# A change to a kernel

A Trainium2 kernel in Tile. Each change is traced through the code before it is run; then its result is given, and at the end why.

## The inputs

From the reference program:

~~~python
D_MODEL = 1024
BATCH = 1
SEQ = 2048
DEPTH = 1
DEC_BATCH = 1
DEC_SEQ = 64
PAST_LEN = 1024
CHUNK = 64
MIX_WIDTH = D_MODEL
HG_WIDTH = MIX_WIDTH // 2
RG_WIDTH = MIX_WIDTH - HG_WIDTH
HG_HEAD_DIM = 128
HG_HEADS = HG_WIDTH // HG_HEAD_DIM
RG_BLOCKS = 8
RG_BLOCK_DIM = RG_WIDTH // RG_BLOCKS
CONV_WIDTH = 4
RG_C = 8.0
D_FF = 4 * D_MODEL
N_MOD = 6
EPS = 1e-6
IN_WIDTH = 4 * HG_WIDTH + 2 * RG_WIDTH
kernel_name = "hymba_hgrn2_rglru_streaming_step"
_drawn_inputs = setup_inputs
def setup_inputs(seed: int = 0) -> dict:
    key = jax.random.key(seed)
    ks = jax.random.split(key, 32)
    nrm = lambda k, shape, s: jax.random.normal(k, shape, jnp.float32) * s
    a_c = jax.random.uniform(ks[0], (DEPTH, RG_WIDTH), jnp.float32, 0.9, 0.999)
    a0 = a_c ** (1.0 / RG_C)
    rg_lambda = jnp.log(a0) - jnp.log1p(-a0)
    return {
        "x_prompt": nrm(ks[1], (BATCH, SEQ, D_MODEL), 1.0),
        "x_sample": nrm(ks[2], (DEC_BATCH, DEC_SEQ, D_MODEL), 1.0),
        "c_prompt": nrm(ks[3], (BATCH, D_MODEL), 1.0),
        "c_sample": nrm(ks[4], (DEC_BATCH, D_MODEL), 1.0),
        "state_hgrn": nrm(ks[5], (DEPTH, DEC_BATCH, HG_HEADS, HG_HEAD_DIM, HG_HEAD_DIM), 0.3),
        "state_rglru": nrm(ks[6], (DEPTH, DEC_BATCH, RG_WIDTH), 0.5),
        "cache_conv": nrm(ks[7], (DEPTH, DEC_BATCH, CONV_WIDTH - 1, RG_WIDTH), 1.0),
        "hg_lb_logits": nrm(ks[8], (DEPTH + 1, HG_WIDTH), 0.5),
        "w_ada": nrm(ks[9], (DEPTH, D_MODEL, N_MOD * D_MODEL), D_MODEL ** -0.5),
        "b_ada": nrm(ks[10], (DEPTH, N_MOD * D_MODEL), 0.02),
        "w_in": nrm(ks[11], (DEPTH, D_MODEL, IN_WIDTH), D_MODEL ** -0.5),
        "hg_norm_gain": 1.0 + nrm(ks[12], (DEPTH, HG_WIDTH), 0.02),
        "conv_w": nrm(ks[13], (DEPTH, CONV_WIDTH, RG_WIDTH), CONV_WIDTH ** -0.5),
        "conv_b": nrm(ks[14], (DEPTH, RG_WIDTH), 0.02),
        "rg_wa": nrm(ks[15], (DEPTH, RG_BLOCKS, RG_BLOCK_DIM, RG_BLOCK_DIM), RG_BLOCK_DIM ** -0.5),
        "rg_ba": nrm(ks[16], (DEPTH, RG_WIDTH), 0.02),
        "rg_wx": nrm(ks[17], (DEPTH, RG_BLOCKS, RG_BLOCK_DIM, RG_BLOCK_DIM), RG_BLOCK_DIM ** -0.5),
        "rg_bx": nrm(ks[18], (DEPTH, RG_WIDTH), 0.02),
        "rg_lambda": rg_lambda,
        "w_out": nrm(ks[19], (DEPTH, MIX_WIDTH, D_MODEL), MIX_WIDTH ** -0.5),
        "w_up": nrm(ks[20], (DEPTH, D_MODEL, D_FF), D_MODEL ** -0.5),
        "w_down": nrm(ks[21], (DEPTH, D_FF, D_MODEL), D_FF ** -0.5),
        "final_gain": 1.0 + nrm(ks[22], (D_MODEL,), 0.02),
    }
def setup_inputs(seed=0):
    import zlib
    import numpy as np
    out = dict(_drawn_inputs(seed))
    spreads = {}
    factors = {'state_hgrn': 6.96,
     'hg_norm_gain': 25.142,
     'rg_ba': 8.0,
     'rg_bx': 8.0,
     'final_gain': 7.604,
     'cache_conv': 3.128}
    for name, (base, spread) in spreads.items():
        noise = np.random.default_rng([zlib.crc32(name.encode()), seed]).standard_normal(out[name].shape)
        drawn = base * np.exp(spread * noise) if base else spread * noise
        out[name] = __import__('jax').numpy.asarray(drawn.astype(out[name].dtype))
    for name, factor in factors.items():
        out[name] = (out[name] * factor).astype(out[name].dtype)
    return out
~~~

## The kernel

This version passes the check below. Parts that the changes do not touch are left out, as marked.

~~~python
from contextlib import ExitStack, contextmanager
import numpy as np
import concourse.bass as bass
import concourse.tile as tile
from concourse import mybir
from concourse._compat import with_exitstack
F32 = mybir.dt.float32
F32R = mybir.dt.float32r
I32 = mybir.dt.int32
U8 = mybir.dt.uint8
AF = mybir.ActivationFunctionType
ALU = mybir.AluOpType
AX = mybir.AxisListType
PSUM = bass.MemoryType.PSUM
DRAM = bass.MemoryType.DRAM
P = 128
D = 1024
KD = 8
DFF = 4096
NH = 4
BLK = 512
LS = 64
EPS = 1e-6
ADA = [20.5, 21.1, 18.0]
AFIN = [25.5, 26.1, 20.0]
PARTS = [0, 1, 2, 4, 3, 5]
SH1, SC1, G1, SC2, SH2, G2 = range(6)
CFG = dict(hd=2, w=6, raw=3, gr='G', f0='GGGGG', blk=32, proj='GG', proj0='GV', vo0='GG', vo='VV', up='VV', down='VV')
KX = ["u0", "w0", "w1", "u1", "w2", "w3", "u2", "u3", "w4", "u4", "w5", "u5", "u6", "u7"]
KA = [17.5, 21.7, 26.5, 31, 35.3, 39.6, 43.9, 48.2]
KW = [19.6, 22, 24.3, 26.6, 33.5, 38]
KID = [1, 0, 4, 2, 5, 6, 7, 3]
RANK = dict(p0=10, p1=12, iv=11.9, og=20, rgi=18, rgs=21.55, p2=20, p3=22, gr=24, o3=11.1, o0=7, o1=7.1, o2=11.2, os=7.4, c0=5, c1=4.0, c2=7, c3=8, cs=9, O=64)
RANKL = dict(p0=5.7, p1=8.0, iv=11.9, og=20, rgi=18, rgs=21.55, p2=21.05, p3=22, gr=24, o3=11.1, o0=7, o1=7.1, o2=8.28, os=6.3, c0=9, c1=8.0, c2=7, c3=8, cs=9, O=64)
RANK0 = dict(p0=6, p1=6.1, iv=11.9, og=16, rgi=18, rgs=21.05, p2=20, p3=26.0, gr=24, o3=14.4, o0=7, o1=7.1, o2=7.2, os=7.4, c0=7.0, c1=6, c2=12.46, c3=7.45, cs=9, O=60)
GELU_C = 1.0 / 0.044715
GELU_K = 2.0 * 0.7978845608028654 * 0.044715
def consts():
    ident = np.eye(P, dtype=np.float32)
    masks = np.zeros((P, 7, 64), np.float32)
    s = np.arange(P)[:, None]
    j = np.arange(64)[None, :]
    for l in range(7):
        hs = 1 << l
        masks[:, l] = s // hs == 2 * (j // hs)
    return ident, masks
IN_UNIT = list(range(24))
# ... lines 48 to 73 left out
    def cols(w, n):
        return w.reshape(KD, P, -1, n).transpose(2, 1, 0, 3)
# ... lines 76 to 105 left out
def hymba_step(ctx: ExitStack, tc: tile.TileContext, i: dict, o: dict):
    nc = tc.nc
    V, S, G, T, Q = nc.vector, nc.scalar, nc.gpsimd, nc.tensor, nc.sync
    SEQ = i["x_prompt"].shape[1]
    NB = SEQ // BLK
# ... lines 111 to 113 left out
    w_up, w_down = i["w_up"], i["w_down"]
    EG = dict(G=G, V=V)[CFG["gr"]]
    EP = [dict(G=G, V=V)[x] for x in CFG["proj"]]
    EP0 = [dict(G=G, V=V)[x] for x in CFG["proj0"]]
    EU = [dict(G=G, V=V)[x] for x in CFG["up"]]
    EV = [dict(G=G, V=V)[x] for x in CFG["vo"]]
    EV0 = [dict(G=G, V=V)[x] for x in CFG["vo0"]]
    ED = [dict(G=G, V=V)[x] for x in CFG["down"]]
    def pool(name, bufs, **k):
        return ctx.enter_context(tc.tile_pool(name=name, bufs=bufs, **k))
# ... lines 124 to 128 left out
    vop = pool("vop", 7)
    hdp = pool("hdp", CFG["hd"])
    xap = pool("xap", 2)
    rowp = pool("rowp", 2)
# ... lines 133 to 138 left out
    x2d = dr.tile([SEQ + LS, D], F32, name="x2d")
    gscr = dr.tile([4, D], F32, name="gscr")
    with tc.high_priority(offset=tc.cur_priority + 1000):
        cols = cst.tile([P, P], F32, name="cols")
        Q.dma_start(cols, i["small"])
        ident = cst.tile([P, P], F32, name="ident")
        Q.dma_start(ident, i["ident"])
        ones = cst.tile([P, 1], F32, name="ones")
        G.memset(ones, 1.0)
        silc = cst.tile([P, 2, KD], F32, name="silc")
        sg = cst.tile([P, 2 * KD], F32, name="silc_sg")
# ... lines 150 to 153 left out
    masks = cst.tile([P, 7, 64], U8, name="masks")
    lbt = cst.tile([P, 6, 4], F32, name="lbt")
    lb, omlb, momlb = lbt[:, 0], lbt[:, 1], lbt[:, 2]
    spt = cst.tile([P, 6, 4], F32, name="spt")
# ... lines 158 to 172 left out
        V.tensor_tensor(z, lam, w, op=ALU.min)
        S.activation(z, z, AF.Exp)
        V.tensor_scalar_max(sp8, w, 0.0)
        V.tensor_scalar(w, z, 2.0, None, op0=ALU.add)
# ... lines 177 to 185 left out
        V.tensor_scalar(sp8, sp8, 8.0, None, op0=ALU.mult)
        V.tensor_scalar(msp8, sp8, -1.0, None, op0=ALU.mult)
    def load_small():
        mraw = xap.tile([P, 7, 64], F32, tag="xa", name="mraw")
        Q.dma_start(mraw, i["masks"])
        G.tensor_copy(masks, mraw)
    Sst = cst.tile([P, NH, P], F32, name="Sst")
    carry = cst.tile([P, 4, 3], F32, name="carry")
    hcol = cst.tile([P, 4], F32, name="hcol")
    hcol_s = cst.tile([P, 4], F32, name="hcol_s")
    carry_s = cst.tile([P, 4, 3], F32, name="carry_s")
    modc = cst.tile([P, 6, 2, KD], F32, name="modc")
    def split_raw(raw, eng):
        wt = wp.tile([P, 2, 1024], F32R, tag="w", name="wt")
        S.copy(wt[:, 0], raw)
        eng.tensor_tensor(wt[:, 1], raw, wt[:, 0].bitcast(F32), op=ALU.subtract)
        return wt
    def load_raw(src, pool_=None, tag="raw", after=None):
        raw = (pool_ or rawp).tile([P, 1024], F32, tag=tag, name="raw")
        d = Q.dma_start(raw, src)
        if after is not None:
            gate(d, after)
        return raw
    kept = {}
    def keep(key):
        kept[key] = dr.tile([P, 2, 1024], F32, name="kept_" + "".join(map(str, key)))
        return kept[key]
    def load_kept(key):
        wt = wp.tile([P, 2, 1024], F32R, tag="w", name="wt")
        G.dma_start(wt, kept[key])
        return wt
    def unit(wmat, u, nco, eng, key=None, b=0):
        if key is not None and b:
            wt = load_kept((key, u))
        else:
            wt = split_raw(load_raw(wmat[u]), eng)
            if key is not None:
                (G if eng is G else Q).dma_start(keep((key, u)), wt.bitcast(F32))
        return wt.rearrange("p a (k c) -> p a k c", c=nco)
    acc0 = []
    HL = ((0, 0), (0, 1), (1, 0))
    def ada_sum(acc, raw, which, k0, n):
        for k in range(n):
            ck = silc[:, which, k0 + k:k0 + k + 1]
            if k0 + k < 2:
                V.tensor_scalar(acc[:, k % 2], raw[:, k], ck, None, op0=ALU.mult)
            else:
                V.scalar_tensor_tensor(acc[:, k % 2], raw[:, k], ck, acc[:, k % 2], op0=ALU.mult, op1=ALU.add)
    def ada_raw(src, own=False):
        raw = xap.tile([P, D], F32, tag="xa", name="raw") if own else rowp.tile([P, 1028], F32, tag="row", name="raw")[:, :1024]
        d = Q.dma_start(raw, src)
        if acc0:
            gate(d, acc0[0])
        return raw
    def ada_fin(acc, which, j):
        V.tensor_add(acc[:, 0], acc[:, 0], acc[:, 1])
        ps = pax.tile([P, 512], F32, tag="ax", name="ps_ada")
        for m in range(2):
            mm = T.matmul(ps[:, m:m + 1], lhsT=acc[:, 0, m * P:(m + 1) * P], rhs=ones, start=True, stop=True)
        V.tensor_add(modc[:, 0:2, which, j], ps[:, 0:2], cols[:, 16 + j:32 + j:8])
        return mm
    def ada_first(which):
        accs = adp.tile([P, 2, 2, 2 * P], F32, tag="ada", name="ada_acc")
        for j in range(KD):
            acc = accs[:, j % 2]
            for k0 in (0, 4):
                raw = ada_raw(w_ada1[j][:, k0:k0 + 4].rearrange("p k c -> p (k c)"))
                ada_sum(acc, raw.rearrange("p (k c) -> p k c", k=4), which, k0, 4)
                if k0 == 0 and j:
                    ada_fin(accs[:, 1 - j % 2], which, j - 1)
                yield
        ada_fin(acc, which, KD - 1)
    def ada_part(part, which, after=None, own=False):
        acc = (rowp if after else adp).tile([P, D], F32, tag="row" if after else "ada", name="ada_acc")
        for k in range(KD):
            src = w_ada2[part - 2, k]
            if after:
                raw = load_raw(src, *((vop, "vo") if k % 2 else (adp, "ada")), after[0])
            else:
                raw = ada_raw(src, own)
            ck = silc[:, which, k:k + 1]
            if k == 0:
                V.tensor_scalar(acc, raw, ck, None, op0=ALU.mult)
            else:
                V.scalar_tensor_tensor(acc, raw, ck, acc, op0=ALU.mult, op1=ALU.add)
            yield
        ps = pax.tile([P, 512], F32, tag="ax", name="ps_ada")
        for k in range(KD):
            T.matmul(ps[:, k:k + 1], lhsT=acc[:, k * P:(k + 1) * P], rhs=ones, start=True, stop=True)
        mc = modc[:, part, which]
        V.tensor_add(mc, ps[:, 0:KD], cols[:, 16 + part * 8:24 + part * 8])
        if part in (G1, G2):
            ps = pax.tile([P, 512], F32, tag="ax", name="ps_row")
            T.transpose(ps[:KD, :P], mc, ident)
            gr = smp.tile([KD, P], F32, tag="grow", name="grow", bufs=1)
            V.tensor_copy(gr, ps[:KD, :P])
            r = (part == G2) * 2 + which
            Q.dma_start(gscr[r].rearrange("(k p) -> k p", p=P), gr)
    def row_load(src, n=P, after=None):
        t = rowp.tile([P, 1028], F32, tag="row", name="row")
        t = t[:, :D]
        d = Q.dma_start(t[:n], src.partition_broadcast(n))
        if after is not None:
            gate(d, after)
        return t
    def rsqrt(ms, n, nn):
        y = smp.tile([P, 8], F32, tag="rsq", name="rsq")
        t = smp.tile([P, 8], F32, tag="rst", name="rst")
        p = smp.tile([P, 8], F32, tag="rsp", name="rsp")
# ... lines 295 to 306 left out
        V.scalar_tensor_tensor(y, p, 1.0, y, op0=ALU.add, op1=ALU.mult)
        return y
    def rms_rstd(x, junk, n):
        ss = smp.tile([P, 8], F32, tag="ss", name="ss")
        S.activation(junk[:n], x[:n], AF.Square, accum_out=ss[:n, 0:1])
        V.tensor_scalar(ss[:n, 0:1], ss[:n, 0:1], 1.0 / D, EPS, op0=ALU.mult, op1=ALU.add)
        return rsqrt(ss, n, 1)
    def norm_T(xn, hn, XT, t0, n, which, psc, psh):
        hv = hn.rearrange("p (k t) -> p k t", t=P)
        for hf in range(2):
            ps = pax.tile([P, 512], F32, tag="ax", name="ps_T")
# ... lines 318 to 328 left out
            S.copy(XT.p[0][:, ks, t0:t0 + n], hv[:, ks, :n])
            V.tensor_tensor(XT.p[1][:, ks, t0:t0 + n], hv[:, ks, :n], XT.p[0][:, ks, t0:t0 + n].bitcast(F32), op=ALU.subtract)
            if which:
                XT.pair(ks)
    class Split:
        def __init__(self, pool, tag, k, name):
            t = pool.tile([P, k, 1216], F32R, tag=tag, name=name)
            self.p, self.s = (t[:, :, 0:576], t[:, :, 640:1216]), t[:, :, 512:640]
        def op(self, q, k, a, e):
            return self.p[q][:, k, a:e]
        def both(self, k):
            return self.s[:, k]
        def pair(self, ks):
            G.tensor_copy(self.s[:, ks, LS:], self.p[1][:, ks, BLK:BLK + LS].bitcast(F32))
    def mg_tile(shape, dt, name):
        return mgp.tile(shape, dt, tag="mg", name=name)
    class Side:
        def __init__(self, name):
            self.t = [mg_tile([P, 1152], F32R, name) for _ in range(4)]
        def hi(self, k, a, e):
            return self.t[k][:, a:e]
        def lows(self, k, a, e):
            if a < BLK:
                yield 0, self.t[k][:, 640 + a:640 + min(e, BLK)]
            if e > BLK:
                a0 = max(a, BLK)
                yield a0 - a, self.t[k][:, LS + a0:LS + e]
        def op(self, q, k, a, e):
            return self.t[k][:, 640 * q + a:640 * q + e]
        def both(self, k):
            return self.t[k][:, BLK:BLK + 2 * LS]
# ... lines 360 to 362 left out
    for b in range(NB):
        B = Block()
        B.b, B.last = b, b == NB - 1
        B.ready, B.late = {}, None
        B.T = BLK + (LS if B.last else 0)
        B.pieces = [(0, 288), (288, 288)] if B.last else [(0, 512)]
        B.toks = [(t * P, P, 0, xp, b * BLK + t * P) for t in range(4)]
        if B.last:
            B.toks = B.toks + [(BLK, LS, 1, xs, 0)]
        B.order = [4, 0, 1, 2, 3] if B.last else [0, 1, 2, 3]
        B.segs = [(0, BLK, 0)] + ([(BLK, LS, 1)] if B.last else [])
        blocks.append(B)
    def rows(tok):
        return P if tok[2] else tok[1]
    def passes(tok, x, k):
        t0, n, which = tok[:3]
        if which:
            return [(x.both(k), 0), (x.both(k), 1)]
        return [(x.op(q, k, t0, t0 + n), a) for a, q in HL]
    def halves(dst, ps, n, which):
        if not which:
            return ps[:n]
        S.copy(dst, ps[n:2 * n])
        V.tensor_tensor(dst, dst, ps[:n], op=ALU.add)
        return dst
    def cuts(B):
        for p0, pn in B.pieces:
            for s0, sn, which in B.segs:
                a, e = max(p0, s0), min(p0 + pn, s0 + sn)
                if a < e:
                    yield (p0, pn), which, a, e
    def gate(dma, ins):
        tc.add_manual_dep(dma.ins, ins.ins.name,
                          mybir.DependencyInfo(mybir.DependencyClass.Sync, mybir.DependencyReason.DATA),
                          reason="late load")
    def x_load(src, n, after, row=False):
        x = rowp.tile([P, 1028], F32, tag="row", name="x_a")[:, :D] if row else xap.tile([P, D], F32, tag="xa", name="x_a")
        d = Q.dma_start(x[:n], src)
        if after is not None:
            gate(d, after)
        return x
    def phase_A1(B, after=None):
        ss = smp.tile([P, 8], F32, tag="ss", name="ss_a")
        for t in range(4):
            x = x_load(xp[B.toks[t][4]:B.toks[t][4] + P], P, after)
            S.activation(x, x, AF.Square, accum_out=ss[:, t:t + 1])
        V.tensor_scalar(ss[:, 0:4], ss[:, 0:4], 1.0 / D, EPS, op0=ALU.mult, op1=ALU.add)
        B.rs = rsqrt(ss, P, 4)
    def phase_A(B, after=None):
        B.XT = Split(xtp, "xt", KD, "XT1")
        if B.last:
            n = LS
            x = x_load(xs, n, after)
            hd = hdp.tile([P, 2560], F32, tag="hd", name="hd_a")
            rs = rms_rstd(x, hd[:, :D], n)
            V.tensor_scalar(x[:n], x[:n], rs[:n, 0:1], None, op0=ALU.mult)
            norm_T(x, hd[:, 0:D], B.XT, BLK, n, 1, SC1, SH1)
        hd = hdp.tile([P, 2560], F32, tag="hd", name="hd_a")
        ps = pax.tile([P, 512], F32, tag="ax", name="ps_rs")
        for t in range(4):
            T.matmul(ps[:, t * P:(t + 1) * P], lhsT=B.rs[:, t:t + 1].to_broadcast([P, P]), rhs=ident, start=True, stop=True)
        rb = hd[:, 0:BLK]
        S.copy(rb, ps)
        for k2 in range(4):
            x = x_load(i["x_t"][B.b, k2], P, after, k2 > 1).rearrange("p (k t) -> p k t", k=2)
            for kk in range(2):
                k = 2 * k2 + kk
                sc, sh = modc[:, SC1, 0, k:k + 1], modc[:, SH1, 0, k:k + 1]
                hi, lo = (y[:, k, :BLK] for y in B.XT.p)
                V.scalar_tensor_tensor(x[:, kk], x[:, kk], sc, rb, op0=ALU.mult, op1=ALU.mult)
                S.activation(hi, x[:, kk], AF.Identity, bias=sh)
                V.scalar_tensor_tensor(lo, x[:, kk], sh, hi.bitcast(F32), op0=ALU.add, op1=ALU.subtract)
    def phase_A0(B):
        raw = [mg_tile([P, 2, BLK], F32, "xT0") for _ in range(4)]
        B.XT = Split(xtp, "xt", KD, "XT1")
        ring = [[hdp.tile([P, 2560], F32, tag="hd", name="ada_h")[:, :2048].rearrange("p (k c) -> p k c", k=KD)]
                for _ in range(2)] + [[mg_tile([P, 4, 2 * P], F32, "ada_w") for _ in range(2)] for _ in range(2)]
        def ada_load(j):
            r = ring[j % 4]
            n = KD // len(r)
            for q, t in enumerate(r):
                Q.dma_start(t, w_ada1[j][:, q * n:q * n + n])
        xs0 = [vop.tile([P, D], F32, tag="vo", name="x_a0") for _ in range(4)]
        ss = smp.tile([P, 8], F32, tag="ss", name="ss_a0")
        def stats(t):
            r0 = B.toks[t][4]
            Q.dma_start(xs0[t], xp[r0:r0 + P])
            junk = xap.tile([P, D], F32, tag="xa", name="junk")
            S.activation(junk, xs0[t], AF.Square, accum_out=ss[:, t:t + 1])
        def tok(t, rs):
# ... lines 453 to 457 left out
            for hf in range(2):
                ps = pax.tile([P, 512], F32, tag="ax", name="ps_T0")
# ... lines 460 to 462 left out
                for q in range(2):
                    S.copy(raw[hf * 2 + q][:, :, t * P:(t + 1) * P],
                           ps[:, q * 256:q * 256 + 256].rearrange("p (q t) -> p q t", t=P))
        ws, ps = {}, {}
        units = [0, 4, 1, 5, 16, 17]
        def get(n):
            c = units[n]
            ws[c] = unit(w_in, IN_UNIT[c], P, G, "in")
            ps[c] = [pmu, pmu, pmu, pmd, pmd, pax][n].tile([P, 512], F32, tag=["mu", "mu", "mu", "md", "md", "ax"][n], name="ps_in")
# ... lines 472 to 478 left out
        def ada_at(j):
            with sec(-1, KX.index(f"u{j}") / 10 + 5):
                ada_load(j)
        for j in range(4):
            ada_at(j)
        accs = adp.tile([P, 2, 2, 2 * P], F32, tag="ada", name="ada_acc")
        def chain(j):
            with sec(-1, 10 + j):
                acc = accs[:, j % 2]
                r = ring[j % 4]
                for q, t in enumerate(r):
                    ada_sum(acc, t, 0, q * (KD // len(r)), KD // len(r))
                if j < KD - 4:
                    ada_at(j + 4)
            return acc
        def modulate(j, acc):
            with sec(-1, 10 + j):
                fin = ada_fin(acc, 0, j)
                h, sc, sh = raw[j // 2][:, j % 2], modc[:, SC1, 0, j:j + 1], modc[:, SH1, 0, j:j + 1]
                S.activation(B.XT.p[0][:, j, :BLK], h, AF.Identity, scale=sc, bias=sh)
                S.activation(h, h, AF.Identity, scale=sc, bias=sh)
                B.late = V.tensor_tensor(B.XT.p[1][:, j, :BLK], h, B.XT.p[0][:, j, :BLK].bitcast(F32), op=ALU.subtract)
            return fin
        for n in range(6):
# ... lines 503 to 505 left out
        for j, n in first_order():
            with tc.issue_after(mm.ins):
# ... lines 508 to 511 left out
                with sec(-1, 10 + j):
                    for q, (a, x) in enumerate(HL):
                        mm = T.matmul(ps[c], lhsT=ws[c][:, a, j], rhs=B.XT.p[x][:, j, :BLK],
                                      start=(j == 0 and q == 0), stop=(j == KD - 1 and q == 2))
        B.ready = {c: [p] for c, p in ps.items()}
    def proj(B, c0):
# ... lines 518 to 521 left out
        for p0, pn in B.pieces:
            ps = pmu.tile([P, 512], F32, tag="mu", name="ps_in")
            for k in range(KD):
                for q, (a, x) in enumerate(HL):
                    T.matmul(ps[:, :pn], lhsT=w[:, a, k], rhs=B.XT.p[x][:, k, p0:p0 + pn],
                             start=(k == 0 and q == 0), stop=(k == KD - 1 and q == 2))
            out.append(ps)
        return out
    def pcuts(B, pss):
        for ((p0, pn), which, a, e), in zip(cuts(B)):
            ps = pss[[x[0] for x in B.pieces].index(p0)]
            s0 = B.segs[which][0]
            yield ps[:, a - p0:e - p0], which, a - s0, e - s0
    def rg_tmp(B):
        if B.b == 0:
            return wp.tile([P, 2048], F32, tag="w", name="rgtmp")
        return rowp.tile([P, 1028], F32, tag="row", name="rgtmp")
    def rg_in(B):
        B.rg = []
        for s0, n, which in B.segs:
            r = Block()
            r.n = n
            if which == 0:
                r.X = [xap.tile([P, 2, BLK], F32, tag="xa", name="rgX") for _ in range(2)]
# ... lines 546 to 550 left out
            else:
                t = adp.tile([P, D], F32, tag="ada", name="rg_s")
# ... lines 553 to 556 left out
                r.carry, r.hcol, r.first = carry_s, hcol_s, False
            B.rg.append(r)
        for c in range(4):
            pss = proj(B, 4 * BLK + c * P)
# ... lines 561 to 568 left out
            for which, r in enumerate(B.rg):
                n = r.n
                if which:
                    G.tensor_copy(r.pad[:, 0:3], cols[:, 108 + c:120:4])
                elif r.first:
                    G.memset(r.pad[:, 0:3], 0.0)
                else:
# ... lines 576 to 581 left out
                for m, dst in enumerate((r.R[c], r.X[c])):
                    ps = pax.tile([P, 512], F32, tag="ax", name="ps_rg")
                    T.matmul(ps[:, :n], lhsT=B.rgw[:, c, m], rhs=r.xc, start=True, stop=True)
                    ba = 84 + 4 * m + c
                    B.sig = S.activation(dst, ps[:, :n], AF.Sigmoid, bias=cols[:, ba:ba + 1])
                V.tensor_mul(r.X[c], r.X[c], r.xc)
    def rg_scan(B):
        with tc.issue_after(B.sig.ins):
            for r in B.rg:
                for c in range(4):
                    S.activation(r.TH[c], r.R[c], AF.Tanh, scale=sp8[:, c:c + 1])
                    S.activation(r.R[c], r.R[c], AF.Exp, scale=msp8[:, c:c + 1])
                    ps = pax.tile([P, 512], F32, tag="ax", name="ps_sq")
# ... lines 595 to 605 left out
    def rg_out(B):
        for c in range(4):
            pss = proj(B, 5 * BLK + c * P)
            hd = rg_tmp(B)
            for psv, which, a, e in pcuts(B, pss):
# ... lines 611 to 616 left out
                V.tensor_mul(u, u, xx)
            mh = B.mix[1].hi(c, 0, B.T)
            S.copy(mh, hd[:, :B.T])
            for q, ml in B.mix[1].lows(c, 0, B.T):
                n = ml.shape[1]
                B.gl = EG.tensor_tensor(ml, hd[:, q:q + n], mh[:, q:q + n].bitcast(F32), op=ALU.subtract)
    def hg_vo(B, m):
        if m == 0:
            B.vo = [vop.tile([P, 2, 512], F32, tag="vo", name="vo") for _ in B.toks]
            B.rgw = vop.tile([P, 4, 2, P], F32, tag="vo", name="rgw")
            Q.dma_start(B.rgw.rearrange("p c m n -> p (c m n)"), i["rg_w"])
            if B.last:
                B.Ss = vop.tile([P, 2 * NH, P], F32, tag="vo", name="Sst_s")[:, :NH]
                Q.dma_start(B.Ss, i["state_hgrn"][0, 0].rearrange("h d v -> d h v"))
        for hf in range(2):
            c0 = (2 + m) * 512 + hf * 256
            ws = [unit(w_in, IN_UNIT[c0 // P] + u, 256, (EV if B.b else EV0)[u], "in", B.b) for u in range(2)]
            for ti, (t0, n, which, _, _) in enumerate(B.toks):
                ps = pmu.tile([P, 512], F32, tag="mu", name="ps_vo")
                ops = [(k, l, a) for k in range(KD) for l, a in passes(B.toks[ti], B.XT, k)]
                for q, (k, l, a) in enumerate(ops):
                    T.matmul(ps[:rows(B.toks[ti]), :256], lhsT=l, rhs=ws[k // 4][:, a, k % 4],
                             start=(q == 0), stop=(q == len(ops) - 1))
                dst = B.vo[ti][:n, m, hf * 256:hf * 256 + 256]
                if which:
                    halves(dst, ps[:, :256], n, which)
                    if m:
                        S.activation(ps[:n, :256], dst, AF.Sigmoid)
                        V.tensor_mul(dst, dst, ps[:n, :256])
                elif m == 0:
                    B.iv = S.copy(dst, ps[:n, :256])
                else:
                    S.activation(dst, ps[:n, :256], AF.Sigmoid)
                    B.og = V.tensor_mul(dst, dst, ps[:n, :256])
    def hg_group(B, tile_, n, C, which):
        g = Block()
        g.base = tile_
        g.n, g.C, g.nch, g.which = n, C, n // C, which
        g.QP, g.KS, g.PT, g.QT, g.FG = (tile_[:, q * n:(q + 1) * n] for q in range(5))
        g.kh = tile_[:, 4 * n:4 * n + g.nch * P]
        return g
    def hg_proj(B, h):
        pq = proj(B, h * P)
        pf = proj(B, 512 + h * P)
        g = hg_group(B, hdp.tile([P, 2560], F32, tag="hd", name="hd_h"), BLK, P, 0)
        g.heads = [h] * 4
        B.hg[h] = g
        if B.last and h == 0:
            B.hg[NH] = hg_group(B, wp.tile([P, 2048], F32, tag="w", name="hg_s"), NH * LS, LS, 1)
# ... lines 666 to 675 left out
    def hg_chunks(B, g):
        C, nch, n = g.C, g.nch, g.n
        g.v = [B.vo[4]] * NH if g.which else B.vo[:4]
        QP, KS, FG, QT, PT = g.QP, g.KS, g.FG, g.QT, g.PT
        for h in sorted(set(g.heads)):
# ... lines 681 to 685 left out
        ps = pax.tile([P, 512], F32, tag="ax", name="ps_dg")
        for c in range(nch):
            T.matmul(ps[:C, c * C:c * C + C], lhsT=KS[:, c * C:c * C + C], rhs=QT[:, c * C:c * C + C], start=True, stop=True)
        V.tensor_tensor(
            PT[:C].rearrange("p (c t) -> p c t", t=C), ps[:C, :n].rearrange("p (c t) -> p c t", t=C),
# ... lines 691 to 694 left out
        while (1 << l) < C:
            hs = 1 << l
            nb = n // (2 * hs)
            ps = pax.tile([P, 512], F32, tag="ax", name="ps_lv")
# ... lines 699 to 701 left out
            for c in range(nch):
                if hs >= CFG["blk"]:
                    for j in range(bc):
                        r0 = 2 * hs * j
                        T.matmul(ps[r0:r0 + hs, c * hs:c * hs + hs], lhsT=kv[:, c * bc + j, 0],
                                 rhs=qv[:, c * bc + j, 1], start=True, stop=True)
                else:
                    T.matmul(ps[:C, c * C // 2:(c + 1) * C // 2].rearrange("p (b h) -> p b h", h=hs),
                             lhsT=KS[:, c * C:c * C + C],
                             rhs=qv[:, c * bc:(c + 1) * bc, 1], start=True, stop=True)
            tv = tot[:, :2 * nb].rearrange("p (b two) -> p b two", two=2)
            V.tensor_tensor(qv[:, :, 1], qv[:, :, 1], tv[:, :, 0:1].to_broadcast([P, nb, hs]), op=ALU.mult)
# ... lines 714 to 728 left out
        ps = pax.tile([P, 512], F32, tag="ax", name="ps_kT")
# ... lines 730 to 734 left out
        psS = pax.tile([P, 512], F32, tag="ax", name="ps_dS")
        for c in range(nch):
            T.matmul(psS[:, c * P:c * P + P], lhsT=khat[:C, c * P:c * P + P], rhs=vh[c], start=True, stop=True)
        pso = pax.tile([P, 512], F32, tag="ax", name="ps_o")
        st = None
        for c in range(nch):
            h = g.heads[c]
            if g.which:
                st = B.Ss[:, h]
            elif c == 0 and B.b:
                st = Sst[:, h]
            po = pso[:C, c * P:c * P + P]
            if st is not None:
                T.matmul(po, lhsT=QP[:, c * C:c * C + C], rhs=st, start=True, stop=False)
            T.matmul(po, lhsT=PT[:C, c * C:c * C + C], rhs=vh[c], start=st is None, stop=True)
            if g.which:
                dst = B.Ss[:, h]
# ... lines 752 to 760 left out
        ms = smp.tile([P, 8], F32, tag="ss", name="ms_o")
# ... lines 762 to 769 left out
        ps = pax.tile([P, 512], F32, tag="ax", name="ps_oT")
        for c in range(nch):
            T.transpose(ps[:, c * C:c * C + C], om[:C, c * P:c * P + P], ident[:C, :C])
        for h in sorted(set(g.heads)):
# ... lines 774 to 776 left out
            m0 = BLK if g.which else 0
            mh = B.mix[0].hi(h, m0, m0 + nn)
            (_, ml), = B.mix[0].lows(h, m0, m0 + nn)
            S.activation(mh, ps[:, c0:c0 + nn], AF.Copy, scale=gn)
            V.scalar_tensor_tensor(ml, ps[:, c0:c0 + nn], gn, mh.bitcast(F32), op0=ALU.mult, op1=ALU.subtract)
    def phase_O(B):
        kid = KID
        rows_g = {}
        for t in B.toks:
            if t[2] not in rows_g:
                rows_g[t[2]] = row_load(gscr[t[2]], t[1], B.gl)
        B.XT = Split(xtp, "xt", KD, "XT2")
        B.x2 = []
        for t0, n, which, src, r0 in B.toks:
            x = vop.tile([P, D], F32, tag="vo", name="x2")
            gate(Q.dma_start(x[:n], src[r0:r0 + n]), B.og)
            B.x2.append(x)
        for half in range(2):
            ws = {}
# ... lines 796 to 798 left out
            for ti, (t0, n, which, src, r0) in enumerate(B.toks):
                ps = pmd.tile([P, 512], F32, tag="md", name="ps_y")
# ... lines 801 to 804 left out
                hd = hdp.tile([P, 2560], F32, tag="hd", name="hd_o")
# ... lines 806 to 816 left out
    def sums_of(B, hd):
        sv = hd[:, :2304].rearrange("p (c t) -> p c t", t=576)
        (A11, A12), (A21, A22) = [[sv[:, 2 * k:2 * k + 2, 256 * h:256 * h + 256] for k in range(2)] for h in range(2)]
        op = {}
        def split(n, raw):
            t = mg_tile([P, 2, 2, 256], F32R, "g" + n)
            op[n] = t[:, 0], t[:, 1]
            S.copy(t[:, 0], raw)
            return V.tensor_tensor(t[:, 1], raw, t[:, 0].bitcast(F32), op=ALU.subtract)
        split("A11", A11)
        split("A12", A12)
        split("A22", A22)
        V.tensor_tensor(A22, A21, A22, op=ALU.add)
        split("S1", A22)
        V.tensor_tensor(A21, A11, A21, op=ALU.subtract)
        V.tensor_tensor(A11, A22, A11, op=ALU.subtract)
        V.tensor_tensor(A12, A12, A11, op=ALU.subtract)
        split("S4", A12)
        split("S2", A11)
        B.ulast = split("S3", A21)
        if B.last:
            f = mg_tile([P, 4, 2, P], F32R, "gs")
            f01 = f[:, 0:2].rearrange("p f c t -> p (f c) t")
            ss = sv[:, :, BLK:BLK + LS]
            S.copy(f01[:, :, :LS], ss)
            G.tensor_tensor(f01[:, :, LS:], ss, f01[:, :, :LS].bitcast(F32), op=ALU.subtract)
            hi, lo = f[:, 2, :, :LS], f[:, 2, :, LS:]
            G.tensor_tensor(ss[:, 0:2], ss[:, 0:2], ss[:, 2:4], op=ALU.add)
            S.copy(hi, ss[:, 0:2])
            G.tensor_tensor(lo, ss[:, 0:2], hi.bitcast(F32), op=ALU.subtract)
            S.mul(f[:, 3], f[:, 0].bitcast(F32), -1.0)
            op["s"] = f
        return op
    def phase_U(B, g):
        plain = B.b == 0 or B.last and g == DFF // 512 - 1
        gt = Side("gt") if plain else None
        hd = hdp.tile([P, 2560], F32, tag="hd", name="hd_u")
        pieces = B.pieces
        if g == 0 and len(pieces) == 1:
            pieces = [(0, 256), (256, 256)]
        ws = {}
        if g == 0:
            todo = [(c, p) for p in pieces for c in range(4)]
        else:
            todo = [(c, p) for c in range(4) for p in pieces]
        for c, (p0, pn) in todo:
            if c not in ws:
                ws[c] = unit(w_up, g * 4 + c, P, EU[c % 2])
            w = ws[c]
            ps = pmu.tile([P, 512], F32, tag="mu", name="ps_u")
            for k in range(KD):
                for q, (a, x) in enumerate(HL):
                    T.matmul(ps[:, :pn], lhsT=w[:, a, k], rhs=B.XT.p[x][:, k, p0:p0 + pn],
                             start=(k == 0 and q == 0), stop=(k == KD - 1 and q == 2))
            r = hd[:, c * 576 + p0:c * 576 + p0 + pn]
            S.activation(r, ps[:, :pn], AF.Relu)
            if not plain:
                S.activation(r, r, AF.Square)
                continue
            gh = gt.hi(c, p0, p0 + pn)
            S.activation(gh, r, AF.Square)
            V.tensor_mul(r, r, r)
            for q, gl in gt.lows(c, p0, p0 + pn):
                n = gl.shape[1]
                B.ulast = V.tensor_tensor(gl, r[:, q:q + n], gh[:, q:q + n].bitcast(F32), op=ALU.subtract)
        return gt if plain else sums_of(B, hd)
    def down_units(g):
        out = []
        for n in (0, 1, "T1", 3, "T2", "T3", "T4"):
            if isinstance(n, str):
                out.append(load_kept((n, g)))
            else:
                out.append(split_raw(load_raw(w_down[g * 4 + n]), V))
        return [t.rearrange("p a (c n) -> p a c n", c=2) for t in out]
    def phase_D0(B, g, gt):
        lastg = g == DFF // 512 - 1
        if g == 0:
            B.acc = [vop.tile([P, D], F32, tag="vo", name="acc") for _ in range(4)]
        ws = {}
        for half, ti in [(h, t) for t in range(4) for h in range(2)] if lastg else [(h, t) for h in range(2) for t in range(4)]:
            if half not in ws:
                ws[half] = [unit(w_down, g * 4 + half * 2 + u, 512, ED[u]) for u in range(2)]
            sl = slice(half * 512, half * 512 + 512)
            ps = pmd.tile([P, 512], F32, tag="md", name="ps_d")
            ops = [(c, l, a) for c in range(4) for l, a in passes(B.toks[ti], gt, c)]
            for q, (c, l, a) in enumerate(ops):
                T.matmul(ps, lhsT=l, rhs=ws[half][c // 2][:, a, c % 2], start=(q == 0), stop=(q == len(ops) - 1))
            ac = B.acc[ti][:, sl]
            if g == 0:
                acc0[:] = [S.copy(ac, ps)]
            else:
                V.tensor_tensor(ac, ac, ps, op=ALU.add)
    def weight_sums(g):
        r11, r12, r21 = (vop.tile([P, D], F32, tag="vo", name="T_raw") for _ in range(3))
        r22 = rowp.tile([P, 1028], F32, tag="row", name="T_raw")[:, :D]
        for n, r in ((0, r11), (2, r12), (3, r22), (1, r21)):
            gate(G.dma_start(r, w_down[g * 4 + n]), acc0[0])
        for n, d, x, y in (("T1", r11, r12, r11), ("T3", r12, r22, r12), ("T2", r22, r22, r11), ("T4", r21, r21, r22)):
            G.tensor_tensor(d, x, y, op=ALU.subtract)
        for n, r in (("T1", r11), ("T3", r12), ("T2", r22), ("T4", r21)):
            hi = rowp.tile([P, 1028], F32R, tag="row", name="T_hi")[:, :D]
            G.tensor_copy(hi, r)
            k = keep((n, g))
            G.dma_start(k[:, 0], hi.bitcast(F32))
            G.tensor_tensor(r, r, hi.bitcast(F32), op=ALU.subtract)
            G.dma_start(k[:, 1], r)
    def phase_W(B, g, op):
        if g == 0:
            B.acc = [vop.tile([P, D], F32, tag="vo", name="acc") for _ in range(4)]
            B.accM = {n: vop.tile([P, 2, 512], F32, tag="vo", name="accM") for n in (1, 6, 7)}
            if B.last:
                B.acc.append(adp.tile([P, D], F32, tag="ada", name="acc_s"))
        ws = down_units(g)
        M = {n: [B.accM[n][:, t] for t in range(2)] for n in (1, 6, 7)}
        for n, ti, half in ((2, 0, 0), (3, 0, 1), (4, 2, 0), (5, 2, 1)):
            M[n] = [B.acc[ti + t][:, half * 512:half * 512 + 512] for t in range(2)]
        def evac(dst, ps):
            if g == 0:
                return S.copy(dst, ps)
            return V.tensor_tensor(dst, dst, ps, op=ALU.add)
        pools = ((pmd, "md"), (pax, "ax"))
        for q, (n, x, wi) in enumerate(((1, "A11", 0), (2, "A12", 1), (5, "S1", 2), (3, "S4", 3), (6, "S2", 4),
                                        (7, "S3", 5), (4, "A22", 6))):
            pool_, tag = pools[q % 2]
            w = ws[wi]
            for t in range(2):
                ps = pool_.tile([P, 512], F32, tag=tag, name="ps_d")
                ops = [(c, y, a) for c in range(2) for a, y in HL]
                for k, (c, y, a) in enumerate(ops):
                    T.matmul(ps, lhsT=op[x][y][:, c, t * P:(t + 1) * P], rhs=w[:, a, c],
                             start=(k == 0), stop=(k == len(ops) - 1))
                last = evac(M[n][t], ps)
                if g == 0 and q == 0:
                    acc0[:] = [last]
            if B.last and wi in (0, 1, 3, 5):
                half, form = {0: (0, 0), 1: (0, 1), 3: (1, 2), 5: (1, 3)}[wi]
                if form % 2 == 0:
                    ps_s = pmu.tile([P, 512], F32, tag="mu", name="ps_s")
                for k in range(4):
                    T.matmul(ps_s, lhsT=op["s"][:, form, k // 2], rhs=w[:, k % 2, k // 2],
                             start=(form % 2 == 0 and k == 0), stop=(form % 2 == 1 and k == 3))
                if form % 2:
                    evac(B.acc[4][:, half * 512:half * 512 + 512], ps_s)
    def combine(B):
        def add(d, s):
            V.tensor_tensor(d, d, s, op=ALU.add)
        M1, M6, M7 = (B.accM[n] for n in (1, 6, 7))
        lo, hi = slice(0, 512), slice(512, 1024)
        for t in range(2):
            add(B.acc[t][:, lo], M1[:, t])
        add(M6, M1)
        for t in range(2):
            add(B.acc[t][:, hi], B.acc[2 + t][:, hi])
            add(B.acc[t][:, hi], M6[:, t])
        add(M7, M6)
        for t in range(2):
            av = B.acc[2 + t].rearrange("p (h c) -> p h c", h=2)
            add(av, M7[:, t].unsqueeze(1).to_broadcast([P, 2, 512]))
    def phase_E(B):
        fg, g2 = row_load(i["final_gain"], P, B.ulast), row_load(gscr[2], P, B.ulast)
        ss = smp.tile([P, 8], F32, tag="ss", name="ss_e")
        for t2 in range(2):
            for t in (2 * t2, 2 * t2 + 1):
                x2 = phase_F0(B, t, g2)
                S.activation(x2, B.acc[t], AF.Square, accum_out=ss[:, t:t + 1])
            s2 = ss[:, 2 * t2:2 * t2 + 2]
            V.tensor_scalar(s2, s2, 1.0 / D, EPS, op0=ALU.mult, op1=ALU.add)
            rs = rsqrt(s2, P, 2)
            for q in range(2):
                ac = B.acc[2 * t2 + q]
                r0 = B.toks[2 * t2 + q][4]
                V.scalar_tensor_tensor(ac, ac, rs[:, q:q + 1], fg, op0=ALU.mult, op1=ALU.mult)
                Q.dma_start(o["y_prompt"][0, r0:r0 + P], ac)
    def phase_D(B, g, gt):
# ... lines 991 to 994 left out
        for ti, half in [(ti, half) for ti in B.order for half in range(2)]:
            if half not in ws:
                ws[half] = [unit(w_down, g * 4 + half * 2 + u, 512, ED[u]) for u in range(2)]
            sl = slice(half * 512, half * 512 + 512)
            t0, n, which, src, r0 = B.toks[ti]
            ac = B.acc[ti]
            if half == 0:
                ss = smp.tile([P, 8], F32, tag="ss", name="ss_f")
                hd = hdp.tile([P, 2560], F32, tag="hd", name="hd_f")
                phase_F0(B, ti, rows2[which])
            ps = pmd.tile([P, 512], F32, tag="md", name="ps_d")
# ... lines 1006 to 1014 left out
    def phase_F0(B, ti, g2):
        t0, n, which, src, r0 = B.toks[ti]
        ac = B.acc[ti]
        x2 = xap.tile([P, D], F32, tag="xa", name="x2r")
        d0 = SEQ if which else r0
        gate(Q.dma_start(x2[:n], x2d[d0:d0 + n]), B.ulast)
        if which:
            hs = xap.tile([P, D], F32, tag="xa", name="hs")
# ... lines 1023 to 1027 left out
    def phase_F(B, ti, fg, ss):
        t0, n, which, src, r0 = B.toks[ti]
        ac = B.acc[ti]
        V.tensor_add(ss[:n, 0:1], ss[:n, 0:1], ss[:n, 1:2])
        V.tensor_scalar(ss[:n, 0:1], ss[:n, 0:1], 1.0 / D, EPS, op0=ALU.mult, op1=ALU.add)
        rs = rsqrt(ss, n, 1)
        dst = o["y_sample"][0] if which else o["y_prompt"][0, r0:r0 + n]
        for sl in (slice(0, 512), slice(512, 1024)):
            V.scalar_tensor_tensor(ac[:n, sl], ac[:n, sl], rs[:n, 0:1], fg[:n, sl], op0=ALU.mult, op1=ALU.mult)
            Q.dma_start(dst[:, sl], ac[:n, sl])
    def run(gens, n):
        while n and gens:
            n -= 1
            if next(gens[0], 0) == 0:
                gens.pop(0)
    def rank_of(b):
        return RANKL if b == NB - 1 else RANK if b else RANK0
    @contextmanager
    def sec(b, rank):
        base = 1000000 * (b + 1) + int(1000 * (rank_of(b)[rank] if isinstance(rank, str) else rank))
        with tc.high_priority(offset=tc.cur_priority - base):
            yield
    def hg_mix(B, h, ra, rb):
        it = hg_chunks(B, B.hg[h])
        with sec(B.b, ra):
            next(it)
        with sec(B.b, rb):
            for _ in it:
                pass
    ivl = []
    ada_p = [ada_part(p, 0, None if blocks[0].last else ivl) for p in range(2, 5)]
    ada_0 = [ada_part(G2, 0, own=True)]
    ada_s = [ada_first(1)] + [ada_part(p, 1) for p in range(2, 6)]
    if blocks[0].last:
        run([ada_first(0)] + ada_0, 99)
        run(ada_s, 99)
        phase_A(blocks[0])
    else:
        phase_A0(blocks[0])
    with sec(-1, 500):
        load_small()
        with tc.issue_after(blocks[0].late.ins) if blocks[0].late else ExitStack():
            gate_consts()
    for B in blocks:
        b = B.b
        B.hg = {}
        B.mix = [Side("mix")]
        if b:
            with sec(b, "p0"):
                hg_proj(B, 0)
        with sec(b, "iv"):
            hg_vo(B, 0)
            ivl.append(B.iv)
        with sec(b, "og"):
            hg_vo(B, 1)
        for h in range(2):
            if h or not b:
                with sec(b, f"p{h}"):
                    hg_proj(B, h)
# ... lines 1087 to 1091 left out
        for h in range(2, 4):
            with sec(b, f"p{h}"):
                hg_proj(B, h)
            hg_mix(B, h, f"c{h}", f"o{h}")
        if B.last:
            hg_mix(B, NH, "cs", "os")
        if ada_p:
            for n in range(3):
                with sec(b, ADA[n]):
                    run(ada_p, 8)
                with sec(b, AFIN[n]):
                    next(ada_p.pop(0), None)
        B.mix.append(Side("mix"))
        with sec(b, "gr"):
            rg_out(B)
        if B.last:
            Q.dma_start(o["S_p"][0, 0].rearrange("h d v -> d h v"), Sst)
            Q.dma_start(o["S_s"][0, 0].rearrange("h d v -> d h v"), B.Ss)
# ... lines 1110 to 1113 left out
                    Q.dma_start(o["cb_p"][0, 0, :, c * P:(c + 1) * P].rearrange("j p -> p j"), carry[:, c])
                    Q.dma_start(o["cb_s"][0, 0, :, c * P:(c + 1) * P].rearrange("j p -> p j"), carry_s[:, c])
        with sec(b, "O"):
            phase_O(B)
        NG = DFF // 512
        gts = []
        for g in range(NG):
            if B.last and g == NG - 1:
                with sec(b, 177):
                    phase_W(B, g - 1, gts[g - 1])
                with sec(b, 178):
                    combine(B)
            with sec(b, 110 + 10 * g):
                gts.append(phase_U(B, g))
            if g == 5 and not B.last:
                with sec(b, 161):
                    phase_A1(blocks[b + 1], B.ulast)
            if g == NG - 1 and not B.last:
                with sec(b, 182):
                    phase_A(blocks[b + 1])
            if g and not (B.last and g == NG - 1):
                with sec(b, 115 + 10 * g):
                    (phase_W if b else phase_D0)(B, g - 1, gts[g - 1])
                with sec(b, 116 + 10 * g):
                    if b == 0:
                        weight_sums(g - 1)
                        if g < 5:
                            run(ada_0, 2 + (g == 4))
                    elif g < 7 and not B.last:
                        run(ada_s, 5)
        with sec(b, 195):
            (phase_D if B.last else phase_W if b else phase_D0)(B, NG - 1, gts[NG - 1])
            if b == 0:
                weight_sums(NG - 1)
        if not B.last:
            with sec(b, 196):
                if b:
                    combine(B)
            with sec(b + 1, 4.5):
                phase_E(B)
def out_specs(seq):
    return [("y_prompt", (1, seq, D)), ("y_sample", (1, LS, D)), ("S_p", (1, 1, NH, P, P)),
            ("h_p", (1, 1, 512)), ("cb_p", (1, 1, 3, 512)), ("S_s", (1, 1, NH, P, P)),
            ("h_s", (1, 1, 512)), ("cb_s", (1, 1, 3, 512))]
def kernel(**inputs):
    import concourse.bacc as _bacc
    from concourse.bass_utils import run_bass_kernel_spmd as _run
    nc = _bacc.Bacc("TRN2", target_bir_lowering=False, num_devices=1)
    arrays, ins, outs = {}, {}, {}
    for name, a in layout(inputs).items():
        arrays[f"in_{name}_dram"] = a
        ins[name] = nc.dram_tensor(f"in_{name}_dram", a.shape, mybir.dt.from_np(a.dtype), kind="ExternalInput").ap()
    specs = out_specs(inputs["x_prompt"].shape[1])
    for name, shape in specs:
        outs[name] = nc.dram_tensor(f"out_{name}_dram", shape, F32, kind="ExternalOutput").ap()
    with tile.TileContext(nc) as tc:
        hymba_step(tc, ins, outs)
    r = _run(nc, [arrays], core_ids=[0])
    return tuple(r.results[0][f"out_{name}_dram"] for name, _ in specs)
~~~

## The check

Each version is built for the chip and then run in the instruction-level simulator with its race detector on. The run must end, and the outputs must be finite and agree with the reference within bounds. A version can fail by a data race, a semaphore race, a deadlock, NaN or inf, wrong values, a read of memory that it has not written, or a refusal by the build. The simulator fills memory that was never written with NaN and refuses most reads of bytes that still belong to an earlier tile. Tile gives a tile its slot at its first write; tiles of one tag take their slots in the order in which the code first writes them, while other ready work may be reordered; a deadlock over slots is found when the kernel is built.

## Change 1, to the kernel above

~~~diff
--- before.py
+++ after.py
@@ -881,13 +881,23 @@
                 B.ulast = V.tensor_tensor(gl, r[:, q:q + n], gh[:, q:q + n].bitcast(F32), op=ALU.subtract)
         return gt if plain else sums_of(B, hd)
     def down_units(g):
-        out = []
-        for n in (0, 1, "T1", 3, "T2", "T3", "T4"):
-            if isinstance(n, str):
-                out.append(load_kept((n, g)))
-            else:
-                out.append(split_raw(load_raw(w_down[g * 4 + n]), V))
-        return [t.rearrange("p a (c n) -> p a c n", c=2) for t in out]
+        u = g * 4
+        r11, r21 = load_raw(w_down[u]), load_raw(w_down[u + 1])
+        r12, r22 = (rowp.tile([P, 1028], F32, tag="row", name="raw")[:, :D] for _ in range(2))
+        Q.dma_start(r12, w_down[u + 2])
+        Q.dma_start(r22, w_down[u + 3])
+        def sub(d, x, y):
+            V.tensor_tensor(d, x, y, op=ALU.subtract)
+        w11 = split_raw(r11, V)
+        w21 = split_raw(r21, V)
+        sub(r11, r12, r11)
+        t1 = split_raw(r11, V)
+        w22 = split_raw(r22, V)
+        sub(r12, r22, r12)
+        sub(r22, r22, r11)
+        sub(r21, r21, r22)
+        t2, t3, t4 = (split_raw(r, V) for r in (r22, r12, r21))
+        return [t.rearrange("p a (c n) -> p a c n", c=2) for t in (w11, w21, t1, w22, t2, t3, t4)]
     def phase_D0(B, g, gt):
         lastg = g == DFF // 512 - 1
         if g == 0:
@@ -906,20 +916,6 @@
                 acc0[:] = [S.copy(ac, ps)]
             else:
                 V.tensor_tensor(ac, ac, ps, op=ALU.add)
-    def weight_sums(g):
-        r11, r12, r21 = (vop.tile([P, D], F32, tag="vo", name="T_raw") for _ in range(3))
-        r22 = rowp.tile([P, 1028], F32, tag="row", name="T_raw")[:, :D]
-        for n, r in ((0, r11), (2, r12), (3, r22), (1, r21)):
-            gate(G.dma_start(r, w_down[g * 4 + n]), acc0[0])
-        for n, d, x, y in (("T1", r11, r12, r11), ("T3", r12, r22, r12), ("T2", r22, r22, r11), ("T4", r21, r21, r22)):
-            G.tensor_tensor(d, x, y, op=ALU.subtract)
-        for n, r in (("T1", r11), ("T3", r12), ("T2", r22), ("T4", r21)):
-            hi = rowp.tile([P, 1028], F32R, tag="row", name="T_hi")[:, :D]
-            G.tensor_copy(hi, r)
-            k = keep((n, g))
-            G.dma_start(k[:, 0], hi.bitcast(F32))
-            G.tensor_tensor(r, r, hi.bitcast(F32), op=ALU.subtract)
-            G.dma_start(k[:, 1], r)
     def phase_W(B, g, op):
         if g == 0:
             B.acc = [vop.tile([P, D], F32, tag="vo", name="acc") for _ in range(4)]
@@ -1056,10 +1052,9 @@
                 pass
     ivl = []
     ada_p = [ada_part(p, 0, None if blocks[0].last else ivl) for p in range(2, 5)]
-    ada_0 = [ada_part(G2, 0, own=True)]
-    ada_s = [ada_first(1)] + [ada_part(p, 1) for p in range(2, 6)]
+    ada_s = [ada_part(G2, 0), ada_first(1)] + [ada_part(p, 1) for p in range(2, 6)]
     if blocks[0].last:
-        run([ada_first(0)] + ada_0, 99)
+        run([ada_first(0)], 99)
         run(ada_s, 99)
         phase_A(blocks[0])
     else:
@@ -1135,16 +1130,10 @@
                 with sec(b, 115 + 10 * g):
                     (phase_W if b else phase_D0)(B, g - 1, gts[g - 1])
                 with sec(b, 116 + 10 * g):
-                    if b == 0:
-                        weight_sums(g - 1)
-                        if g < 5:
-                            run(ada_0, 2 + (g == 4))
-                    elif g < 7 and not B.last:
-                        run(ada_s, 5)
+                    if b == 0 and g < 7:
+                        run(ada_s, 9)
         with sec(b, 195):
             (phase_D if B.last else phase_W if b else phase_D0)(B, NG - 1, gts[NG - 1])
-            if b == 0:
-                weight_sums(NG - 1)
         if not B.last:
             with sec(b, 196):
                 if b:
~~~

### Trace

1. The diff, hunk by hunk.
 - `down_units`: replaces three raw splits and four `load_kept` reads with four weight loads (two in tag `raw`, two in tag `row`), four `V` subtractions in place, and seven `split_raw` calls (tag `w`).
 - `weight_sums` is deleted, with its `vop`/`rowp` tiles, GPSIMD work and DRAM writes under `("T1", g)` to `("T4", g)`.
 - Generators: `ada_0` is dropped. `ada_part(G2, 0)`, now without `own`, moves to the head of `ada_s`, so its raws use tag `row` instead of `xa`.
 - The branch for a one-block sequence loses `+ ada_0`.
 - Main loop: `weight_sums(g - 1)` goes. The runs of 2, 2, 2, 3 steps of `ada_0` in block 0 and of 5 steps of `ada_s` in the middle blocks become `if b == 0 and g < 7: run(ada_s, 9)`.
 - The last `weight_sums(NG - 1)` goes.

2. The algebra of `down_units`. With `r11, r21, r12, r22` loaded from units 0, 1, 2, 3, the old code formed T1 = r12 − r11, T3 = r22 − r12, T2 = r22 − T1, T4 = r21 − T2. The new code runs `sub(r11, r12, r11)`, `sub(r12, r22, r12)`, `sub(r22, r22, r11)`, `sub(r21, r21, r22)`: the same four values. Are originals lost too early? `w11 = split_raw(r11, V)` and `w21 = split_raw(r21, V)` read before `r11` and `r21` are overwritten, and `w22` is split before `sub(r22, ...)`. The result list is (w11, w21, t1, w22, t2, t3, t4), the old order 0, 1, T1, 3, T2, T3, T4. Values agree.

3. Operands. The subtractions run on VectorE over F32 SBUF tiles of 1024 columns; `[:, :D]` cuts 1028 to 1024. An output identical to one input is not a partial overlap. `split_raw` writes F32R through `S.copy` and then the low half, as its other callers do. All are legal SBUF operands starting at partition 0.

4. Slots: can seven `w` tiles with `CFG['w']` 6 block? If the pool has six slots, t4 waits for the first to free, w11. Its readers are the matmuls of `(1, "A11", 0)`, first in the product loop, needing only w11, `op["A11"]` and PSUM. None needs t4. The old list also made seven `w` tiles, but the closing fact is that w11's consumers do not depend on t4.

5. Slots of `row`, two: `r12` and `r22` are live together. Does anything between their first write and last read take a third `row` slot? Inside `down_units` nothing does. Their last reads are the splits of t3 and t2 and `sub(r21, r21, r22)`, which need `w` slots five and six and no later `row` tile. `raw` holds r11 and r21.
 At g = 7 of a middle block `phase_A(blocks[b + 1])` writes two `row` tiles, k2 = 2 and 3, before `phase_W(6)` in code. Their consumers need `B.rs`, `rb` and `B.XT`, which depend on work coded earlier (phase_U of 6 and 7, phase_W of 5), not on phase_W(6). `phase_E` then takes two tiles after phase_W(7). No cycle appears.

6. Removed names: does anyone still read `kept[("T1", g)]`? Only `down_units` did, and it no longer does. `load_kept((key, u))` in `unit` still reads keys of `"in"`, written in block 0. The `acc0[0]` gate for `ada_raw` is set in `phase_D0` at phase g−1 = 0, which is coded before the first `run`, so `acc0` is filled.

7. Trips of `run`. The loop is `n -= 1; if next(gens[0], 0) == 0: gens.pop(0)`. A yield gives None, which differs from 0; exhaustion gives 0. A generator therefore costs its yields plus one.
 `ada_part` yields once per k, 8 times, so 9 steps. `ada_first` yields for 8 values of j and 2 of k0, 16 times, so 17 steps.
 Old: `ada_0` cost 9 and got 2+2+2+3 = 9. `ada_s` cost 17 + 4·9 = 53 and got 5 steps at g = 1..6 in blocks 1 and 2 (NB = 2048/512 = 4), 60 in all. Both finished.
 New: `ada_s` costs 9 + 17 + 36 = 62.

8. How many steps does the new code give? The call stands inside `if g and not (...)`, with `b == 0 and g < 7`, so g = 1, 2, 3, 4, 5, 6: six calls of 9, or 54. First call: `ada_part(G2, 0)`, 9 steps, complete. Calls two and three: 18 steps, the 17 of `ada_first(1)` and one of part 2. After 54 steps, 26 went to the first two generators and 28 remain: parts 2, 3 and 4 take 27, and part 5 gets one. Part 5 is `G2`, from `SH1, SC1, G1, SC2, SH2, G2 = range(6)`. It stops at its first yield, after one `tensor_scalar` into `acc`.

9. Could another printed call finish it? `run(ada_s, 99)` is under `if blocks[0].last`, false with four blocks. `run(ada_p, 8)` serves another list. Parts of the block loop are left out, but the old printed counts were sufficient by themselves and the diff adds no call elsewhere.

10. What is never written: for part 5 and which = 1, `V.tensor_add(mc, ...)` into `modc[:, 5, 1]` and `Q.dma_start(gscr[r]...)` with r = 2 + 1 = 3. The other rows of `gscr` are written: 0 and 2 for the prompt, 1 by part 2 of which = 1. No other line shown writes row 3.

11. Who reads it? In the last block `B.toks` includes the sample entry with which = 1, and `phase_D` calls `phase_F0(B, ti, rows2[which])`. The lines that fill `rows2` are left out, as is the tail of `phase_F0`. Still, the sample's second gate exists in only two places, `gscr[3]` and `modc[:, 5, 1]`, and neither gets a value. `phase_E` uses `gscr[2]` for the prompt's gate, matching the row formula. Whichever holds the sample's gate is read unwritten.

12. The rest of the early schedule: parts 3 and 4 of which = 1 and `ada_first(1)` finish in block 0, before the last block's `phase_A` reads `modc[:, SC1, 1]`. Those reads are served. The abandoned `acc` of part 5 has one write and no later accessor, so its slot can be released.

13. Weighing. The new weight sums hold in value and no slot cycle was found. The step count, 54 against 62, is fixed at build time and holds on every schedule: the sample's G2 row is loaded from memory that no instruction wrote. The simulator has NaN there, so NaN in the sample output is the neighbouring description; the read itself comes first. The forecast is a read of never-written memory in the last block.

Verdict before the run: it reads memory that it has not written, or goes out of bounds (chance of passing: 4 in 100).

### Result

The version produced NaN or inf.

~~~text
NonfiniteError: gscr_100 has 65536 nan elements, 100%
~~~

## Trying a fix

Steps 8 and 10 found this fault: `ada_s` stops short in part 5, so `gscr[3]` is never stored. The message names `gscr_100`, and its 65536 elements are 64 × 1024, one row of width `D` broadcast to the `LS` sample rows, all NaN.

~~~diff
--- before.py
+++ after.py
@@ -1132,5 +1132,5 @@
                 with sec(b, 116 + 10 * g):
                     if b == 0 and g < 7:
-                        run(ada_s, 9)
+                        run(ada_s, 11)
         with sec(b, 195):
             (phase_D if B.last else phase_W if b else phase_D0)(B, NG - 1, gts[NG - 1])
~~~

Six calls of 11 give 66 steps against the 62 needed, so part 5 ends in block 0 in the sixth call and stores `gscr[3]`. The first call still completes the prompt's `G2`. Added are seven more `row` loads in block 0, of a kind that already built there, and two short PSUM uses. What remains is the untested end of the last block, where the NaN may have hidden a wrong value or a race; the algebra argues against it. Chance of passing: 88 in 100.

The patched version passed the check.

The run confirms that 66 steps finish `ada_s` and that the seven further loads in tag `row` build; the patched version was not run on a chip. The patch cures the fault: row 3 of `gscr` is now stored, in block 0. It keeps the whole change, and the four spare calls of `next` are not even made, since `gens` is then empty. Another place to mend was the condition `b == 0 and g < 7`, widened to middle blocks; that was not run.

## Why change 1 failed

The rule is that `run` emits only as much of a generator as its fixed count reaches: the code after the last yield of `ada_part`, which stores the row, exists only if one further `next` is made. Before the change the counts left seven steps to spare in `ada_s`, over two blocks, and none in `ada_0`. By the code a chip would be harmed too (not run): the sample's second gate would be whatever bytes the scratch held.

The trace in hindsight. The forecast named the right fault, an unwritten row that is read, but the result is classed as NaN or inf, the neighbouring description that step 13 ranked second. Step 8 decided the fault, with the costs from step 7, and step 10 found the unwritten row. Step 4 is incomplete: in the last block `w11` is also read by the `ps_s` matmuls at `wi` 0, which do not need t4 either, so its conclusion stands. Step 11 rested on left-out lines, those that fill `rows2` and the tail of `phase_F0`, and left open whether the gate is taken from `gscr[3]` or `modc[:, 5, 1]`; the message settles that `gscr` is read. The patched version keeps the new `down_units`, so the doubts on values and slots in steps 2 to 5 are closed as far as the check goes.

To carry over. When a change moves generators between lists or alters the step count of a fixed-budget driver, add up yields plus one exhaustion step per generator and compare with the calls that really run; an unfinished generator silently omits its final writes.
